# A change to a kernel

A Trainium2 kernel in raw Bass for eight cores. Each change is traced through the code before it is run; then its result is given, and at the end why.

## The inputs

From the reference program:

~~~python
D_MODEL = 1024
BATCH = 4
SEQ = 4096
DEPTH = 4
DEC_BATCH = 8
DEC_SEQ = 32
PAST_LEN = 2048
CHUNK = 64
N_MIXERS = 4
EXPAND = 2
D_INNER = EXPAND * D_MODEL
MLP_BLOCK = 128
MLP_GROUPS = 8
MLP_GROUP_W = D_INNER // MLP_GROUPS
SCONV_W = 3
CCONV_W = 31
POOL_WINDOWS = (2, 4, 8, 16)
POOL_GROUPS = len(POOL_WINDOWS)
POOL_GROUP_W = D_INNER // POOL_GROUPS
POOL_HIST = max(POOL_WINDOWS) - 1
EPS = 1e-6
kernel_name = "hybrid_streaming_encoder_step"
def setup_inputs(seed: int = 0) -> dict:
    key = jax.random.key(seed)
    ks = jax.random.split(key, 32)
    f32 = jnp.float32
    D, E = D_MODEL, D_INNER
    def nrm(k, shape, scale=1.0):
        return jax.random.normal(k, shape, f32) * scale
    return {
        "x_prompt": nrm(ks[0], (BATCH, SEQ, D)),
        "x_sample": nrm(ks[1], (DEC_BATCH, DEC_SEQ, D)),
        "state_conv_b": nrm(ks[2], (DEC_BATCH, SCONV_W - 1, E)),
        "state_conv_c": nrm(ks[3], (DEC_BATCH, CCONV_W - 1, E), 0.5),
        "state_pool_d": nrm(ks[4], (DEC_BATCH, POOL_HIST, E)),
        "c_prompt": nrm(ks[5], (BATCH, D)),
        "c_sample": nrm(ks[6], (DEC_BATCH, D)),
        "w_ada": nrm(ks[7], (DEPTH, D, 3 * D), 0.5 * D ** -0.5),
        "b_ada": nrm(ks[8], (DEPTH, 3 * D), 0.02),
        "g_norm": 1.0 + nrm(ks[9], (DEPTH, D), 0.02),
        "w_in_a": nrm(ks[10], (D, 3 * E), D ** -0.5),
        "ln_a_g": 1.0 + nrm(ks[11], (E,), 0.02),
        "ln_a_b": nrm(ks[12], (E,), 0.02),
        "w_s_a": nrm(ks[13], (MLP_GROUPS, MLP_BLOCK, MLP_BLOCK), MLP_BLOCK ** -0.5),
        "b_s_a": 1.0 + nrm(ks[14], (MLP_GROUPS, MLP_BLOCK), 0.02),
        "w_out_a": nrm(ks[15], (E, D), E ** -0.5),
        "w_in_b": nrm(ks[16], (D, 4 * E), D ** -0.5),
        "w_conv_b": nrm(ks[17], (SCONV_W, E), SCONV_W ** -0.5),
        "w_out_b": nrm(ks[18], (E, D), E ** -0.5),
        "w_in_c": nrm(ks[19], (D, 3 * E), D ** -0.5),
        "w_conv_c": nrm(ks[20], (CCONV_W, E), CCONV_W ** -0.5),
        "b_conv_c": nrm(ks[21], (E,), 0.02),
        "ln_c_g": 1.0 + nrm(ks[22], (E,), 0.02),
        "ln_c_b": nrm(ks[23], (E,), 0.02),
        "w_out_c": nrm(ks[24], (E, D), E ** -0.5),
        "w_in_d": nrm(ks[25], (D, 2 * E), D ** -0.5),
        "w_pool_d": nrm(ks[26], (POOL_GROUPS, POOL_GROUP_W, POOL_GROUP_W), POOL_GROUP_W ** -0.5),
        "scale_pool_d": 1.0 + nrm(ks[27], (E,), 0.1),
        "w_out_d": nrm(ks[28], (E, D), E ** -0.5),
        "g_final": 1.0 + nrm(ks[29], (D,), 0.02),
    }
~~~

## The kernel

This version passes the check below. Parts that the changes do not touch are left out, as marked.

~~~python
import numpy as np
import concourse.bass as bass
import concourse.mybir as mybir
from concourse.bass_utils import run_bass_kernel_spmd
F32 = mybir.dt.float32
BF16 = mybir.dt.bfloat16
ALU = mybir.AluOpType
AF = mybir.ActivationFunctionType
AX = mybir.AxisListType.X
XY = mybir.AxisListType.XY
D = 1024
E = 2048
EPS = 1e-6
HALO = 50
# ... lines 15 to 29 stand in the diff
CST = [("c", 16), ("gn", 32), ("bada", 96), ("gf", 8), ("maskc", 1), ("invc", 64), ("prm", 128), ("st", 16 * 47)]
CST_OFF = {}
_o = 0
for _n, _w in CST:
    CST_OFF[_n] = (_o, _w)
    _o += _w
CST_W = _o
CST_HEAD = 16 + 32 + 96
def span(g, late):
    o = LATE if g == 0 and late else 0
    return HOFF[g] + o, NCOL[g] - o
def v3(v, a):
    return v.rearrange("p (a b) -> p a b", a=a)
def eorder(l):
    return [e for e in range(16) if e not in LAST[l]] + list(LAST[l])
class Signal:
    def __init__(self, nc, name, known):
        self.sem = nc.alloc_semaphore(name)
        self.n = 0
        self.at = {}
        self.known = known.get(name, {})
    def tick(self, *key, by=1):
        self.n += by
        self.at[key] = self.n
        return by
    def __getitem__(self, key):
        return self.known.get(key if isinstance(key, tuple) else (key,), 1)
class Pair:
    def __init__(self, known):
        self.turn = 0
        self.slot = {}
        self.out = {}
        self.held = {}
        self.known = known
    def take(self, key):
        self.turn ^= 1
        self.slot[key] = self.turn
        before = self.held.get(self.turn)
        self.held[self.turn] = key
        return self.turn, before
    def of(self, key):
        return self.known["slot"].get(key, 0)
    def emptied(self, key, signals):
# ... lines 73 to 76 left out
        self.sem = [nc.alloc_semaphore("ring_%d" % i) for i in range(NSLOT)]
# ... lines 78 to 88 left out
        free, place, count, after, k = list(range(NSLOT)), {}, [0] * NSLOT, {}, 0
# ... lines 90 to 112 left out
def build_program(known):
# ... lines 114 to 147 left out
    ps = Pair(known["psum"])
# ... lines 149 to 204 left out
    PS = nc.alloc_psum_tensor("ps", [128, 4096], F32)[:, :]
# ... lines 206 to 210 left out
    def ring_ap(spec):
        i = ring.slot(spec)
        return ringT[:, i * 2048:(i + 1) * 2048]
    def whole(g, sl, late=False):
        return PSB[:, 3 * sl:3 * sl + 3, 0:span(g, late)[1] // 3]
    def pieces(g, sl, late=False):
        W = span(g, late)[1] // 3
        if g == 0:
            return [(PSB[:, 3 * sl:3 * sl + 3, 0:W], 0, span(0, late)[1], 3, 0)]
        t = NPA - 2 * W
        return [(PSB[:, 3 * sl:3 * sl + 2, 0:W], 0, 2 * W, 2, 0),
                (PSB[:, 3 * sl + 2, 0:t], 2 * W, t, 1, 0),
                (PSB[:, 3 * sl + 2, t:t + 32], NPA, 32, 1, 1)]
    def shp(ap, nb):
        return v3(ap, nb) if nb > 1 else ap
    def norm_of(l, g):
        gn, ln = (1, l) if g == 0 else (0, l + 1)
        return gn, ln, 1 if l == 2 else 0
    def norm_span(g, l):
        c0 = 0 if (l == 0 and g == 0) else span(g, l > 2)[0]
        n = XCOL[g] - c0
        return c0, n, n // 3
    def apply_plan(lag):
        return {4: (0, 1, 2), 5: (3, 4), 6: (5, 6), 7: (7,)} if lag else {3: (0,), 4: (1, 2), 5: (3, 4), 6: (5, 6), 7: (7,)}
    RB, QD = 0, 1152
    SCR = {0: 2560, 1: 6528, 3: 8000}
    GV, VN, JK, GBC, WR, LB, RBB, RBS, BBS = 0, 3072, 4096, 4608, 7680, 8192, 8448, 9472, 2048
    W32 = v3(tf(6656, 1024), 8)
    rs_f, rss_f = tf(VN, 1024), tf(JK, 256)
    biasL, biasR, biasRS = tb(LB, 512), tb(RBB, 2048), tb(RBS, 512)
    vn = tb(VN, 2048)
    wr = v3(tb(WR, 1024), 8)
    gbc = tf(GBC, 2048)
    outb = outP[2].rearrange("p a b -> p (a b)").bitcast(BF16)
    gvs, vns, wrs = wrep.bitcast(F32), outb[:, 0:512], v3(outb[:, 512:576], 2)
    w32s = v3(histG.rearrange("p a b -> p (a b)").bitcast(F32)[:, 0:64], 2)
    SO = 24
    fx = stat[:, 0:16]
    wrepT = v3(wrep, 16)
    def blocks0(g):
        if g == 0:
            return [(0, 0, HALO, XTRA)] + [(128 + 128 * i, HALO + 128 * i, 128, 0) for i in range(8)]
        return [(128 * i, 128 * i, 128, 0) for i in range(8)]
# ... lines 254 to 260 stand in the diff
        return base, base + 1088, base + 2176
    SIG, GB, RBUF, WD, SQ, YB = 0, (1088, 1664), (2240, 4480), (6720, 7232), 7744, (8320, 8896)
    ZS = [576 * i for i in range(6)]
    MEAN, RST, TT, FM, FV = 4544, 5632, (3456, 6720, 7808), 8896, 9280
    def geo2(g):
        NI = NCOL[g]
        NC = span(g, True)[1]
        WB = NC if g == 0 else NC + 30
        return NI, NC, NI - NC, NC // 2, WB // 2, WB // 2 + 12
    def even_odd(G, a, n, nb=1):
        return v3(G, 2)[:, :, a // 2:(a + n) // 2].rearrange("p r (b m) -> p b r m", b=nb)
    def pairs(ap, nb=1):
        if nb > 1 and len(ap.shape) == 3:
            return ap.rearrange("p b (m r) -> p b r m", r=2)
        return ap.rearrange("p (b m r) -> p b r m", b=nb, r=2)
    def conv_parts(WC):
        n1 = 352
        n2 = WC - n1
        return [(0, 0, 0, n1, 0), (0, 1, 0, n2, n1), (1, 2, 0, n1, 0), (1, 1, n2, n2, n1)]
    def conv_taps(ci):
        return tb(WD[ci], 1024)
    FOLDS = ((3, 2), (1, 0))
    def fold_specs(q):
        return [("pool", q), ("wT", 2 * q), ("wT", 2 * q + 1)], [("fold", 2 * q), ("fold", 2 * q + 1)]
    PV, SM, DL, PD, H3 = (0, 1152, 2304), (3456, 4608), (5760, 6848), 16, 15
    CORDER3 = [c for gq in (3, 2, 1, 0) for c in range(4 * gq, 4 * gq + 4)]
    pooled = tf(8512, 512)
    WL = NCOL[1] // 3
    QL = WL // 4
    sd_l, bd_l, mk_l = tf(1600, QL), tf(1728, WL), tf(2112, 4)
    def sq_l(d):
        return tb(2176 + 192 * d, WL)
    def tensor(h):
        bank = {}
        def weights(spec):
            ring.ask(spec)
            h.wait_ge(ring.sem[ring.slot(spec)], ring.landed(spec))
            return ring_ap(spec)
        def slot(key):
            sl, before = ps.take(key)
            if before is not None:
                h.wait_ge(*ps.emptied(before, signals))
            return sl
# ... lines 304 to 313 left out
        def inproj(key, g, w, ci, late=False):
            sl = slot(key)
            pr, W = in_pairs(g, w, ci, late)
            steps(sl, W, pr).then_inc(pe.sem, pe.tick(*key))
        def inproj_pair(l, keys, g, ws, late=False):
            sls, before = zip(*[ps.take(k) for k in keys])
            for lo, hi in ((0, HEAD_K), (HEAD_K, 8)):
# ... lines 321 to 379 left out
        def phase0(g):
            for it in range(8):
                spec = ("in0", it, g)
                if it == 0:
                    inproj_pair(0, [("u", g, 0), ("u", g, 1)], g, [(spec, 0), (spec, 1)])
                else:
                    w = v3(weights(spec), 8)
                    for ci in range(2):
                        inproj(("u", g, 2 * it + ci), g, w, ci)
                ring.drop(spec, pe.n)
                ada_hook(0, g, it)
# ... lines 391 to 394 left out
            nb = len(blocks)
            first_bank = notes["first_bank"][g] = 0 if ps.turn == 1 else 4
            def front(bi, nqs):
                hc = blocks[bi][0]
                b0 = first_bank if bi == 0 else 0
                for nq in nqs:
# ... lines 401 to 408 left out
                    for kh in range(2):
# ... lines 410 to 414 left out
                        if bi == nb - 1:
# ... lines 416 to 423 left out
            def back(bi):
# ... lines 425 to 429 left out
                else:
                    h.wait_ge(dve.sem, dve["mix", g, bi - 1, 3])
                if g == 1 and bi == 3:
                    h.wait_ge(dve.sem, dve["s8"])
                if g == 1 and bi == 4:
                    h.wait_ge(dve.sem, dve["mix", 1, "s", 3])
                mix_bias(bi, no, w0, biasR)
                for bk_ in range(4):
                    if bk_ % 2 == 0:
                        h.wait_ge(dve.sem, dve["vn", g, bi, bk_ // 2])
                    if bk_ == 0:
                        h.wait_ge(act.sem, act["wr", g, bi])
                    pv = v3(PSB[:, 4 + bk_, :], 4)
                    for i in range(4):
                        cc = bk_ * 4 + i
                        ins = h.matmul(pv[:, i, 0:no], lhsT=vn[0:128, cc * 128:(cc + 1) * 128], rhs=wr[0:128, cc // 2, w0:w0 + no],
                                       start=False, stop=True, skip_group_check=True)
                    ins.then_inc(pe.sem, pe.tick("mix", g, bi, bk_))
            def sample_front():
                h.wait_ge(act.sem, act["vg", 1, 2, 1])
                for kc in range(8):
                    for nq in range(4):
                        ins = h.matmul(PSB[32 * nq:32 * nq + 32, 2, :], lhsT=hT[:, kc, NPA:NPA + 32], rhs=v3(ring_ap(vspec[nq * 2 + kc // 4]), 4)[:, kc % 4, :],
                                       start=(kc == 0), stop=(kc == 7), skip_group_check=True)
                ins.then_inc(pe.sem, pe.tick("sv"))
            def sample_stats():
                h.wait_ge(dve.sem, dve["mix", 1, 2, 3])
                h.wait_ge(act.sem, act["ssq"])
                h.matmul(PSB[:, 7, 0:2], lhsT=qsum, rhs=stat[:, SO:SO + 2], start=True, stop=True).then_inc(pe.sem, pe.tick("sst"))
            def sample_back():
                h.wait_ge(dve.sem, dve["mix", 1, 3, 3])
                mix_bias("s", 32, 0, biasRS)
                h.wait_ge(dve.sem, dve["vns", 3])
                h.wait_ge(act.sem, act["wrs"])
                for i in range(4):
                    for bk_ in range(4):
                        r = 32 * bk_
                        ins = h.matmul(v3(PSB[:, 4 + bk_, :], 4)[:, i, 0:32], lhsT=vns[r:r + 32, i * 128:(i + 1) * 128], rhs=wrs[r:r + 32, i // 2, :],
                                       start=False, stop=True, skip_group_check=True)
                ins.then_inc(pe.sem, pe.tick("mix", 1, "s", 3))
            for bi in range(nb):
                front(bi, (0, 1))
                if g == 1 and bi == 4:
                    sample_stats()
                if g == 1 and bi == 5:
                    sample_back()
                front(bi, (2, 3))
                if bi:
                    back(bi - 1)
                if g == 1 and bi == 2:
                    sample_front()
            ada_hook(0, g, 8)
            ps.turn = 1
            ps.held = {}
            h.wait_ge(act.sem, act["vg", g, nb - 1, 1])
            for it in range(8):
# ... lines 486 to 495 stand in the diff
                ada_hook(0, g, 9 + it)
        def phase1(g):
            for it in range(8):
                specs = [("in1", b * 8 + it, g) for b in (1, 2, 3, 0)]
                for sp in specs:
                    ring.ask(sp)
                if it == 0:
                    inproj_pair(1, [("cg", g, 0), ("hv", g, 0)], g, [(specs[0], 0), (specs[1], 0)])
                for ci in range(2):
                    c = 2 * it + ci
                    for j, nm in enumerate(("cg", "hv", "z1", "bg")):
                        if c or j > 1:
                            w = weights(specs[j]) if ci == 0 else ring_ap(specs[j])
                            inproj((nm, g, c), g, v3(w, 8), ci)
                for sp, nm in zip(specs, ("cg", "hv", "z1", "bg")):
                    ring.drop(sp, pe.at[nm, g, 2 * it + 1])
                ada_hook(1, g, it)
        def fold(q, k):
            wspec, ospec = fold_specs(q)
            if k == 0:
                for sp in wspec:
                    weights(sp)
                for sp in ospec:
                    ring.ask(sp)
            wp = v3(ring_ap(wspec[0]), 4)
            sl = slot(("fold", q, k))
            for u in range(2):
                d = 2 * k + u
                for cc in range(4):
                    ins = h.matmul(PSB[:, 3 * sl + u, :], lhsT=v3(ring_ap(wspec[1 + cc // 2]), 2)[:, cc % 2, d * 128:(d + 1) * 128], rhs=wp[:, cc, :],
                                   start=(cc == 0), stop=(cc == 3))
            if k == 0:
                for fi in range(4):
                    for cc in range(4):
                        ins = h.matmul(PSB[:, 3 * sl + 2, 16 * fi:16 * fi + 15], lhsT=wp[:, cc, fi * 128:(fi + 1) * 128], rhs=hist3[:, 4 * q + cc, :],
                                       start=(cc == 0), stop=(cc == 3))
            ins.then_inc(pe.sem, pe.tick("fold", q, k))
            if k == 3:
                for sp in wspec + ospec:
                    ring.drop(sp, pe.n)
        def phase2(g):
            NI, NC, CO, HC, WC, RW = geo2(g)
            W = NC // 3
# ... lines 539 to 551 left out
                ins.then_inc(pe.sem, pe.tick("cv", g, c))
            def sums(c):
                h.wait_ge(act.sem, act["sq2", g, c])
                for src, b in ((ysT[:, c, 0:NC], 6), (tb(SQ, NC), 7)):
                    for q in range(3):
                        ins = h.matmul(PSB[32 * q:32 * q + 32, b, 0:W], lhsT=onesE, rhs=src[:, q * W:(q + 1) * W],
                                       start=(c == 0), stop=(c == 15), skip_group_check=True)
                ins.then_inc(pe.sem, pe.tick("sum2", g, c))
            def ztile(c):
                spec = ("in2", 16 + c // 2, g)
                w = v3(weights(spec) if c % 2 == 0 else ring_ap(spec), 8)
                inproj(("z2", g, c), g, w, c % 2, late=True)
                if c % 2:
                    ring.drop(spec, pe.n)
            def bcast(nm, src_o, sig, val):
                sl = slot((nm, g))
                h.wait_ge(sig.sem, val)
                for q in range(3):
                    ins = h.matmul(PSB[:, 3 * sl + q, 0:W], lhsT=sel[32 * q:32 * q + 32, :], rhs=tf(src_o, W)[32 * q:32 * q + 32, :],
                                   start=True, stop=True)
                ins.then_inc(pe.sem, pe.tick(nm, g))
            for i in range(16):
                specs = [("in2", i // 2, g), ("in2", 8 + i // 2, g)]
                for sp in specs:
                    ring.ask(sp)
                if i == 0:
                    inproj_pair(2, [("ag", g, 0), ("a", g, 0)], g, [(specs[1], 0), (specs[0], 0)])
                else:
                    for nm, sp in (("ag", specs[1]), ("a", specs[0])):
                        w = weights(sp) if i % 2 == 0 else ring_ap(sp)
                        inproj((nm, g, i), g, v3(w, 8), i % 2)
                if i % 2 == 1:
                    for sp, nm in zip(specs, ("a", "ag")):
                        ring.drop(sp, pe.at[nm, g, i])
                    ada_hook(2, g, i // 2)
                if i >= 2:
                    conv(i - 2)
                if i >= 5:
                    sums(i - 5)
            qa, qb = FOLDS[g]
            conv(14)
            ztile(0)
            sums(11)
# ... lines 595 to 603 stand in the diff
            ztile(2)
            sums(15)
            ztile(3)
            bcast("mean", FM, dve, dve["mean", g])
            ztile(4)
            fold(qb, 0)
            bcast("rstd", FV, act, act["root2", g])
            ztile(5)
            for c in range(2, 16):
                if c + 4 < 16:
                    ztile(c + 4)
                    ada_hook(2, g, c + 4)
                    if c + 4 in (7, 9, 11):
                        fold(qb, (c - 1) // 2)
        def phase3(g):
            for j, c in enumerate(CORDER3):
                specs = [("wpv", c // 2, g), ("in3", 8 + c // 2, g)]
                for sp in specs:
                    ring.ask(sp)
                if j == 0:
                    inproj_pair(3, [("pv", g, c), ("z3", g, c)], g, [(sp, c % 2) for sp in specs], True)
                else:
                    for nm, sp in (("pv", specs[0]), ("z3", specs[1])):
                        w = weights(sp) if j % 2 == 0 else ring_ap(sp)
                        inproj((nm, g, c), g, v3(w, 8), c % 2, late=True)
                if j % 2 == 1:
                    for sp, nm in zip(specs, ("pv", "z3")):
                        ring.drop(sp, pe.at[nm, g, c])
                    ada_hook(3, g, j // 2)
                    if g == 1 and j // 2 in (2, 4):
                        pooled_rows(j // 2 // 2 - 1)
        def pooled_rows(p):
            specs = [("in3", 4 * p + q) for q in range(4)]
            ws = [v3(weights(sp), 8) for sp in specs]
            h.wait_ge(dve.sem, dve["tail"])
            for kc in range(8):
                for q in range(4):
                    ins = h.matmul(PSB[32 * q:32 * q + 32, 6 + p, 0:256], lhsT=sc32[:, kc, :], rhs=ws[q][:, kc, :],
                                   start=(kc == 0), stop=(kc == 7), skip_group_check=True)
            ins.then_inc(pe.sem, pe.tick("rows", p))
            for sp in specs:
                ring.drop(sp, pe.n)
        def out_phase(l, g):
# ... lines 647 to 655 left out
            for lo, hi in zip(CUTS[l], CUTS[l][1:]):
# ... lines 657 to 752 left out
    def scalar(h):
# ... lines 754 to 758 left out
        def root(g, l):
            q96 = tf(QD, norm_span(g, l)[2])[0:96, :]
            h.wait_ge(dve.sem, dve["rec", g, l])
            h.activation(out=q96, in_=q96, func=AF.Sqrt).then_inc(act.sem, act.tick("root", g, l))
        def bc_out(g, l):
            _, n, W = norm_span(g, l)
            sl = ps.of(("nbc", g, l))
            h.wait_ge(pe.sem, pe["nbc", g, l])
            h.activation(out=v3(tf(RB, n), 3), in_=PSB[:, 3 * sl:3 * sl + 3, 0:W], func=AF.Copy).then_inc(act.sem, act.tick("bc", g, l))
            ps.out[("nbc", g, l)] = ("act", act.n)
        def ada_out(l, part, scr):
            h.wait_ge(pe.sem, pe["ada", l, part])
            h.activation(out=tf(scr, 256), in_=PSB[:, 6, 0:256], func=AF.Copy).then_inc(act.sem, act.tick("ada", l, part))
        def ada_hook(l, g, i):
            tab = ADA.get((l, g), {})
            if i in tab:
                ada_out(*tab[i], SCR[l])
        def phase0(g):
            for c in range(16):
                sl = ps.of(("u", g, c))
                h.wait_ge(pe.sem, pe["u", g, c])
                h.activation(out=v3(ysT[:, c, 0:NCOL[g]], 3), in_=whole(g, sl), func=AF.Gelu).then_inc(act.sem, act.tick("u", g, c))
                ps.out[("u", g, c)] = ("act", act.n)
                if c % 2:
                    ada_hook(0, g, c // 2)
            nb = len(blocks0(g))
            first_bank = known["first_bank"].get(g, 0)
            def front(bi):
                so = (bi % 2) * 10
                b0 = first_bank if bi == 0 else 0
                for hf in range(2):
                    gv = gvh(bi, hf)
                    if g == 0 and bi == 0 and hf == 0:
                        h.wait_ge(dve.sem, dve["biasL"])
                    if 2 * bi + hf >= 3:
                        h.wait_ge(dve.sem, dve[("vn", g) + divmod(2 * bi + hf - 3, 2)])
                    h.wait_ge(pe.sem, pe["v", g, bi, 2 * hf + 1, 1])
                    if hf:
                        h.wait_ge(act.sem, act.n)
                    h.activation(out=gv, in_=PS[:, b0 * 512 + hf * 1024:b0 * 512 + (hf + 1) * 1024], func=AF.Gelu,
                                 accum_out=stat[:, so + hf:so + hf + 1]).then_inc(act.sem, act.tick("vg", g, bi, hf))
                    if g == 0 and bi == 0 and hf == 0:
                        h.wait_ge(dve.sem, dve["lo", "s"])
# ... lines 802 to 807 stand in the diff
                    h.wait_ge(pe.sem, pe["mix", g, bi - 1, 3])
                h.activation(out=wr, in_=W32, func=AF.Copy, scale=stat[:, (bi % 2) * 10 + 6:(bi % 2) * 10 + 7]).then_inc(act.sem, act.tick("wr", g, bi))
            def sample_front():
                h.wait_ge(pe.sem, pe["sv"])
                h.activation(out=gvs, in_=PSB[:, 2, :], func=AF.Gelu, accum_out=stat[:, SO:SO + 1]).then_inc(act.sem, act.tick("sg"))
                h.wait_ge(act.sem, act.n)
                h.activation(out=tb(JK, 512), in_=gvs, func=AF.Square, accum_out=stat[:, SO + 1:SO + 2]).then_inc(act.sem, act.tick("ssq"))
            def sample_scale():
                h.wait_ge(landing("wss"), 64)
                h.wait_ge(pool.sem, pool["rsS"])
                h.activation(out=wrs, in_=w32s, func=AF.Copy, scale=stat[:, SO + 6:SO + 7]).then_inc(act.sem, act.tick("wrs"))
# ... lines 819 to 830 stand in the diff
            for c in range(16):
                z, nz = zt0(g, c)
# ... lines 833 to 843 stand in the diff
            NC = NCOL[g]
            for c in range(16):
                CG = cut1(c)[0]
                sl = ps.of(("cg", g, c))
                if c >= 2:
                    h.wait_ge(dve.sem, dve["ys", 1, g, c - 2])
                h.wait_ge(pe.sem, pe["cg", g, c])
                h.activation(out=v3(tf(CG, NC), 3), in_=whole(g, sl), func=AF.Copy).then_inc(act.sem, act.tick("cg", g, c))
                ps.out[("cg", g, c)] = ("act", act.n)
                sl = ps.of(("z1", g, c))
                h.wait_ge(pe.sem, pe["z1", g, c])
                h.activation(out=v3(ysT[:, c, 0:NC], 3), in_=whole(g, sl), func=AF.Silu).then_inc(act.sem, act.tick("z1", g, c))
                ps.out[("z1", g, c)] = ("act", act.n)
                if c % 2:
                    ada_hook(1, g, c // 2)
        def phase2(g):
            NI, NC, CO, HC, WC, RW = geo2(g)
            W = NC // 3
            def sigmoid(c):
                sl = ps.of(("ag", g, c))
                if c:
                    h.wait_ge(dve.sem, dve["glu" if g else "gl", g, c - 1])
                h.wait_ge(pe.sem, pe["ag", g, c])
                h.activation(out=v3(tf(SIG, NI), 3), in_=whole(g, sl), func=AF.Sigmoid).then_inc(act.sem, act.tick("sig", g, c))
                ps.out[("ag", g, c)] = ("act", act.n)
            def square2(c):
                ci = c % 2
                h.wait_ge(landing("back%d" % ci), 32 * (8 * g + c // 2 + 1))
                if c:
                    h.wait_ge(pe.sem, pe["sum2", g, c - 1])
                h.activation(out=tb(SQ, NC), in_=ysT[:, c, 0:NC], func=AF.Square).then_inc(act.sem, act.tick("sq2", g, c))
            def conv_out(c):
                ci = c % 2
                sl = ps.of(("cv", g, c))
                Y = v3(tb(YB[ci], 2 * HC), 2)
                if 8 * g + c // 2:
                    h.wait_ge(landing("back%d" % ci), 32 * (8 * g + c // 2))
                h.wait_ge(pe.sem, pe["cv", g, c])
                for hf, bk_, at, n, m0 in conv_parts(WC):
                    segs = [(0, n, m0)] if g == 0 or m0 == 0 else [(0, NPA // 2 - m0, m0), (n - 16, 16, NPA // 2)]
                    for o, k, d in segs:
                        h.activation(out=Y[:, hf, d:d + k], in_=PSB[:, 3 * sl + bk_, at + o:at + o + k], func=AF.Identity,
                                     bias=prmT[:, c, (3, 7)[hf]:(3, 7)[hf] + 1]).then_inc(act.sem, act.tick("cv", g, c))
                ps.out[("cv", g, c)] = ("act", act.n)
            def z_out(c):
                sl = ps.of(("z2", g, c))
                if c >= 6:
                    h.wait_ge(dve.sem, dve["ys", 2, g, c - 6])
                h.wait_ge(pe.sem, pe["z2", g, c])
                h.activation(out=v3(tb(ZS[c % 6], NC), 3), in_=whole(g, sl, True), func=AF.Silu).then_inc(act.sem, act.tick("z2", g, c))
                ps.out[("z2", g, c)] = ("act", act.n)
            def bc2(nm, dst):
                sl = ps.of((nm, g))
                h.wait_ge(pe.sem, pe[nm, g])
                h.activation(out=v3(tf(dst, NC), 3), in_=PSB[:, 3 * sl:3 * sl + 3, 0:W], func=AF.Copy).then_inc(act.sem, act.tick(nm, g))
                ps.out[(nm, g)] = ("act", act.n)
            def norm_silu(c):
                t = tf(TT[c % 3], NC)
                h.wait_ge(dve.sem, dve["n2", g, c])
                h.activation(out=ysT[:, c, 0:NC].rearrange("p (m r) -> p r m", r=2), in_=v3(t, 2), func=AF.Silu,
                             scale=prmT[:, c, 4:5], bias=prmT[:, c, 5:6]).then_inc(act.sem, act.tick("n2", g, c))
            def fold_out(q, k):
                sl = ps.of(("fold", q, k))
                h.wait_ge(pe.sem, pe["fold", q, k])
                for hf in range(2):
                    o = v3(ring_ap(("fold", 2 * q + hf)), 8)[:, 2 * k:2 * k + 2, :]
                    h.activation(out=o, in_=PSB[:, 3 * sl:3 * sl + 2, 256 * hf:256 * hf + 256], func=AF.Copy).then_inc(act.sem, act.tick("fold", q, k, hf))
                ps.out[("fold", q, k)] = ("act", act.n)
            for i in range(16):
                sigmoid(i)
                if i % 2:
                    ada_hook(2, g, i // 2)
                if i >= 5:
                    square2(i - 5)
                if i >= 2:
                    conv_out(i - 2)
            qa, qb = FOLDS[g]
            conv_out(14)
# ... lines 922 to 933 stand in the diff
            h.activation(out=tf(FV, W)[0:96, :], in_=tf(FV, W)[0:96, :], func=AF.Sqrt).then_inc(act.sem, act.tick("root2", g))
            warm(AF.Silu, ("z2", g))
            z_out(4)
            bc2("rstd", RST)
            norm_silu(0)
            z_out(5)
            norm_silu(1)
            for c in range(2, 16):
                if c + 4 < 16:
                    z_out(c + 4)
                    ada_hook(2, g, c + 4)
                    if c + 4 in (7, 9, 11):
                        fold_out(qb, (c - 1) // 2)
                norm_silu(c)
        def phase3(g):
            NC = span(g, True)[1]
            wd = H3 + (NC if g == 0 else NC + H3)
            for j, c in enumerate(CORDER3):
                pv = tf(PV[j % 3], PD + wd)[:, PD:PD + wd]
                if j < 3:
                    h.wait_ge(dve.sem, dve["pad", g, j])
                else:
                    h.wait_ge(dve.sem, dve["dl", g, j - 3])
                if g == 1:
                    h.activation(out=pv[:, 0:H3], in_=outP[3][:, c, :], func=AF.Copy).then_inc(act.sem, act.tick("hist", c))
                    h.activation(out=pv[:, H3 + NPA:2 * H3 + NPA], in_=stT[:, c, HS[3]:HS[3] + H3], func=AF.Copy).then_inc(act.sem, act.tick("hist", c, 1))
                sl = ps.of(("pv", g, c))
                h.wait_ge(pe.sem, pe["pv", g, c])
                for src, cc, n, nb, smp in pieces(g, sl, True):
                    h.activation(out=shp(pv[:, H3 + cc + smp * H3:H3 + cc + smp * H3 + n], nb), in_=src, func=AF.Copy).then_inc(act.sem, act.tick("pv", g, c))
                ps.out[("pv", g, c)] = ("act", act.n)
                sl = ps.of(("z3", g, c))
                h.wait_ge(pe.sem, pe["z3", g, c])
                h.activation(out=v3(ysT[:, c, 0:NC], 3), in_=whole(g, sl, True), func=AF.Silu).then_inc(act.sem, act.tick("ys3z", g, c))
                ps.out[("z3", g, c)] = ("act", act.n)
                if j % 2:
                    ada_hook(3, g, j // 2)
                    if g == 1 and j // 2 in (2, 4):
                        p = j // 2 // 2 - 1
                        h.wait_ge(pe.sem, pe["rows", p])
                        h.activation(out=pooled[:, 256 * p:256 * p + 256], in_=PSB[:, 6 + p, 0:256], func=AF.Copy).then_inc(act.sem, act.tick("rows", p))
        def out_phase(l, g):
            gn, ln, lag = norm_of(l, g)
# ... lines 977 to 1028 left out
    def vector(h):
# ... lines 1030 to 1119 left out
        def phase0(g):
            blocks = blocks0(g)
            nb = len(blocks)
            for it in range(8):
                if g == 0 and it == 0:
                    mix_bias()
                ada_hook(0, g, it)
            def row_stats(bi):
# ... lines 1128 to 1138 left out
                for hf in range(2):
                    h.scalar_tensor_tensor(out=vn[:, hf * 1024:(hf + 1) * 1024], in0=gvh(bi, hf), scalar=st(3), in1=gbc[:, hf * 1024:(hf + 1) * 1024],
                                           op0=ALU.subtract, op1=ALU.mult).then_inc(dve.sem, dve.tick("vn", g, bi, hf))
            def gate_u(key, oc, no):
                for bk_ in range(4):
                    y = ysT[:, 4 * bk_:4 * bk_ + 4, oc:oc + no]
                    h.wait_ge(pe.sem, pe["mix", g, key, bk_] if key != "s" else pe["mix", 1, "s", 3])
                    h.tensor_tensor(out=y, in0=v3(PSB[:, 4 + bk_, :], 4)[:, :, 0:no], in1=y, op=ALU.mult).then_inc(dve.sem, dve.tick("mix", g, key, bk_))
            def back(bi):
                gate_u(bi, blocks[bi][1], blocks[bi][2])
            def sample_stats():
                st = lambda i: stat[:, SO + i:SO + i + 1]
                h.wait_ge(pe.sem, pe["sst"])
                h.tensor_scalar(out=st(3), in0=PSB[:, 7, 0:1], scalar1=1.0 / E, scalar2=None, op0=ALU.mult).then_inc(dve.sem, dve.tick("s3"))
                h.tensor_scalar(out=st(8), in0=PSB[:, 7, 1:2], scalar1=1.0 / E, scalar2=EPS, op0=ALU.mult, op1=ALU.add).then_inc(dve.sem, dve.tick("s8"))
                h.wait_ge(dve.sem, dve["s3"])
                h.tensor_scalar(out=st(4), in0=st(3), scalar1=st(3), scalar2=None, op0=ALU.mult).then_inc(dve.sem, dve.tick("s4"))
                h.wait_ge(dve.sem, dve.n)
                h.tensor_scalar(out=st(5), in0=st(8), scalar1=st(4), scalar2=None, op0=ALU.subtract).then_inc(dve.sem, dve.tick("s5"))
                for q in range(4):
                    r = slice(32 * q, 32 * q + 32)
                    h.scalar_tensor_tensor(out=vns[r, :], in0=gvs[r, :], scalar=stat[r, SO + 3:SO + 4], in1=gbc[r, 512 * q:512 * q + 512],
                                           op0=ALU.subtract, op1=ALU.mult).then_inc(dve.sem, dve.tick("vns", q))
            def vrows_work():
                h.wait_ge(pool.sem, pool["rsS"])
                h.tensor_scalar(out=gvs, in0=gvs, scalar1=stat[:, SO + 3:SO + 4], scalar2=stat[:, SO + 6:SO + 7],
                                op0=ALU.subtract, op1=ALU.mult).then_inc(dve.sem, dve.tick("vr0"))
                for q in range(4):
                    r = slice(32 * q, 32 * q + 32)
                    h.wait_ge(dve.sem, dve.n)
                    h.tensor_tensor(out=gvs[r, :], in0=gvs[r, :], in1=gbc[r, 512 * q:512 * q + 512], op=ALU.mult).then_inc(dve.sem, dve.tick("vr1", q))
                h.wait_ge(landing("lnb"), 64)
                h.wait_ge(dve.sem, dve.n)
                h.tensor_tensor(out=gvs, in0=gvs, in1=tf(BBS, 512), op=ALU.add).then_inc(dve.sem, dve.tick("vrows"))
            for bi in range(nb):
                if g == 1 and bi == 4:
                    sample_stats()
                if g == 1 and bi == 5:
                    gate_u("s", NPA, 32)
                if bi == nb - 1:
                    row_stats(bi - 1)
                if bi:
                    back(bi - 1)
                if bi != nb - 2:
                    row_stats(bi)
# ... lines 1184 to 1194 stand in the diff
                    vrows_work()
                if c % 2:
                    ada_hook(0, g, 9 + c // 2)
        def phase1(g):
            NC = NCOL[g]
            H = 2
            wd = NC if g == 0 else NC + H
            for c in range(16):
                CG, P, AC = cut1(c)
                p, a = tf(P, 1088), tf(AC, 1088)
                if g == 0:
                    h.memset(p[:, 0:H], 0.0).then_inc(dve.sem, dve.tick("p0", g, c))
                else:
                    h.tensor_copy(out=p[:, 0:H], in_=outP[1][:, c, :]).then_inc(dve.sem, dve.tick("ph", g, c))
                    h.tensor_copy(out=p[:, H + NPA:2 * H + NPA], in_=stT[:, c, 0:H]).then_inc(dve.sem, dve.tick("p0", g, c))
                sl = ps.of(("hv", g, c))
                h.wait_ge(act.sem, act["cg", g, c])
                h.wait_ge(pe.sem, pe["hv", g, c])
                for src, cc, n, nb, smp in pieces(g, sl):
                    h.tensor_tensor(out=shp(p[:, H + cc + smp * H:H + cc + smp * H + n], nb), in0=shp(tf(CG + cc, n), nb), in1=src,
                                    op=ALU.mult).then_inc(dve.sem, dve.tick("hv", g, c))
                ps.out[("hv", g, c)] = ("dve", dve.n)
                if g == 0:
                    if c == 0:
                        h.wait_ge(landing("cst1"), 16)
                    h.wait_ge(dve.sem, dve.n)
                    h.tensor_scalar_mul(out=p[:, HALO:HALO + H], in0=p[:, HALO:HALO + H], scalar1=maskc[:, 0:1]).then_inc(dve.sem, dve.tick("pm", g, c))
                    h.wait_ge(dve.sem, dve.n)
                    h.tensor_copy(out=outP[1][:, c, :], in_=p[:, NC:NC + H]).then_inc(dve.sem, dve.tick("pt", g, c))
                else:
                    h.wait_ge(dve.sem, dve.n)
                    h.tensor_copy(out=outP[1][:, c, :], in_=p[:, NPA:NPA + H]).then_inc(dve.sem, dve.tick("cb_p", c))
                    h.tensor_copy(out=outS[1][:, c, :], in_=p[:, NC + H:NC + 2 * H]).then_inc(dve.sem, dve.tick("cb_s", c))
                h.tensor_scalar_mul(out=a[:, 0:wd], in0=p[:, 2:2 + wd], scalar1=prmT[:, c, 2:3]).then_inc(dve.sem, dve.tick("t2", g, c))
                for k in (1, 0):
                    h.wait_ge(dve.sem, dve.n)
                    h.scalar_tensor_tensor(out=a[:, 0:wd], in0=p[:, k:k + wd], scalar=prmT[:, c, k:k + 1], in1=a[:, 0:wd],
                                           op0=ALU.mult, op1=ALU.add).then_inc(dve.sem, dve.tick("tap", g, c, k))
                sl = ps.of(("bg", g, c))
                h.wait_ge(pe.sem, pe["bg", g, c])
                h.wait_ge(dve.sem, dve.n)
                for src, cc, n, nb, smp in pieces(g, sl):
                    h.tensor_tensor(out=shp(tf(CG + cc, n), nb), in0=shp(a[:, cc + smp * H:cc + smp * H + n], nb), in1=src,
# ... lines 1238 to 1244 left out
        def phase2(g):
# ... lines 1246 to 1252 left out
            def glu(c):
# ... lines 1254 to 1267 left out
                for src, cc, n, nb, smp in pieces(g, sl):
                    h.tensor_tensor(out=even_odd(G, H + cc + smp * H, n, nb), in0=pairs(tf(SIG + cc, n), nb), in1=pairs(src, nb),
# ... lines 1270 to 1359 left out
        def phase3(g):
            NC = span(g, True)[1]
            HL = HALO - LATE
# ... lines 1363 to 1510 left out
    def gpsimd(h):
# ... lines 1512 to 1526 left out
        def phase0(g):
            for it in range(8):
                refill(("in0", it, g))
                ada_hook(0, g, it)
            nb = len(blocks0(g))
# ... lines 1532 to 1535 left out
            for bi in range(nb):
# ... lines 1537 to 1539 left out
                if bi == nb - 1:
# ... lines 1541 to 1545 left out
                if bi != nb - 2:
                    rsqrt(bi)
            for it in range(8):
                refill(("in0", 16 + it, g))
                ada_hook(0, g, 9 + it)
        def phase1(g):
            for it in range(8):
                for b in (1, 2, 3, 0):
                    refill(("in1", b * 8 + it, g))
                if g == 0 and it == 0:
                    h.wait_ge(landing("vrows"), 64)
                    h.dma_start(out=wrep, in_=wrep_d).then_inc(landing("wrep"), 16)
                ada_hook(1, g, it)
# ... lines 1559 to 1569 left out
        def phase2(g):
            NI, NC, CO, HC, WC, RW = geo2(g)
            def ztile(c):
                if c % 2:
                    refill(("in2", 16 + c // 2, g))
# ... lines 1575 to 1591 left out
            ztile(0)
            ztile(1)
            fold_end(qa)
            for c in range(2, 6):
                ztile(c)
            for c in range(2, 16):
                if c + 4 < 16:
                    ztile(c + 4)
# ... lines 1600 to 1625 left out
    def sync(h):
        def phase0(g):
# ... lines 1628 to 1640 left out
            else:
                h.wait_ge(dve.sem, dve["vn", 1, 7, 1])
# ... lines 1643 to 1803 left out
~~~

## The check

Each version is built for the chip and then run in the instruction-level simulator with its race detector on. The run must end, and the outputs must be finite and agree with the reference within bounds. A version can fail by a data race, a semaphore race, a deadlock, NaN or inf, wrong values, a read of memory that it has not written, or a refusal by the build. The simulator fills memory that was never written with NaN and refuses most reads of bytes that still belong to an earlier tile.

## Change 1, to the kernel above

~~~diff
--- before.py
+++ after.py
@@ -15,15 +15,15 @@
 XTRA = 128 - HALO
 NPA = 1024
 NCOL = (HALO + NPA, NPA + 32)
-LATE = 18
+LATE = 30
 HOFF = (XTRA, 0)
 XCOL = (XTRA + NCOL[0], NCOL[1])
-HEAD_K = 6
+HEAD_K = 4
 NSLOT = 8
 GW = 1120
 HIST = {1: 2, 2: 30, 3: 15}
 HS = {1: 0, 2: 2, 3: 32}
-CUTS = {0: (0, 12, 16), 1: (0, 12, 16), 2: (0, 8, 11, 13, 16), 3: (0, 12, 16)}
+CUTS = {0: (0, 10, 16), 1: (0, 10, 16), 2: (0, 8, 11, 13, 16), 3: (0, 10, 16)}
 LAST = {0: (12, 13, 14, 15), 1: (12, 13, 14, 15), 2: (12, 13, 14, 15), 3: (0, 1, 2, 3)}
 ADA = {(0, 0): {12: (0, 2)}, (0, 1): {1: (1, 0), 3: (1, 1)}, (1, 0): {1: (1, 2), 3: (2, 2), 5: (2, 0)},
        (1, 1): {1: (2, 1), 3: (3, 0), 5: (3, 1)}, (3, 0): {3: (3, 2)}}
@@ -254,7 +254,7 @@
     def gvh(bi, hf):
         return tf(GV + ((2 * bi + hf) % 3) * 1024, 1024)
     def zt0(g, c):
-        t = [0, 576, 1152, 1728] if g == 0 else [6656, RBB, RBB + 544]
+        t = [0, 576, 1152, 1728] if g == 0 else [1056, 528, 0]
         return tb(t[c % len(t)], NCOL[g]), len(t)
     def cut1(c):
         base = (c % 2) * 3264
@@ -486,10 +486,14 @@
                 spec = ("in0", 16 + it, g)
                 w = v3(weights(spec), 8)
                 for ci in range(2):
-                    if it == 1 and ci == 0:
+                    c = 2 * it + ci
+                    if c == 1:
+                        h.wait_ge(dve.sem, dve["mix", g, nb - 2, 1])
+                    if c == 4:
                         h.wait_ge(dve.sem, dve["mix", g, nb - 1, 1])
-                    inproj(("z0", g, 2 * it + ci), g, w, ci)
-                    if it + ci == 0:
+                    inproj(("z0", g, c), g, w, ci)
+                    if c == 2:
+                        h.wait_ge(act.sem, act["z0", g, 1])
                         back(nb - 1)
                         ps.turn = 1
                 ring.drop(spec, pe.n)
@@ -595,9 +599,9 @@
             fold(qa, 0)
             sums(12)
             fold(qa, 1)
+            ztile(1)
             conv(15)
             fold(qa, 2)
-            ztile(1)
             sums(13)
             fold(qa, 3)
             sums(14)
@@ -802,6 +806,8 @@
                     h.wait_ge(act.sem, act.n)
                     h.activation(out=tb(JK, 1024), in_=gv, func=AF.Square,
                                  accum_out=stat[:, so + 2 + hf * 6:so + 3 + hf * 6]).then_inc(act.sem, act.tick("vsq", g, bi, hf))
+                    if bi == nb - 1 and hf == 0:
+                        scale_w(bi - 1)
             def scale_w(bi):
                 h.wait_ge(pool.sem, pool["rs", g, bi])
                 if bi:
@@ -819,12 +825,10 @@
             for bi in range(nb):
                 if g == 1 and bi == 4:
                     sample_scale()
-                if bi == nb - 1:
-                    scale_w(bi - 1)
                 front(bi)
                 if g == 1 and bi == 2:
                     sample_front()
-                if bi != nb - 2:
+                if bi < nb - 2:
                     scale_w(bi)
                 if bi == nb - 1:
                     warm(AF.Silu, ("z0", g))
@@ -833,11 +837,13 @@
                 sl = ps.of(("z0", g, c))
                 if c >= nz:
                     h.wait_ge(dve.sem, dve["ys", 0, g, c - nz])
-                if c == 0:
-                    h.wait_ge(act.sem, act["wr", g, nb - 1])
+                if c < 2:
+                    h.wait_ge(dve.sem, dve["vn", g, nb - 2 + c, 1])
                 h.wait_ge(pe.sem, pe["z0", g, c])
                 h.activation(out=v3(z, 3), in_=whole(g, sl), func=AF.Silu).then_inc(act.sem, act.tick("z0", g, c))
                 ps.out[("z0", g, c)] = ("act", act.n)
+                if c == 0:
+                    scale_w(nb - 1)
                 if c % 2:
                     ada_hook(0, g, 9 + c // 2)
         def phase1(g):
@@ -922,12 +928,12 @@
             square2(11)
             z_out(0)
             square2(12)
+            square2(13)
+            z_out(1)
             conv_out(15)
-            z_out(1)
-            square2(13)
             square2(14)
+            square2(15)
             z_out(2)
-            square2(15)
             z_out(3)
             bc2("mean", MEAN)
             h.wait_ge(dve.sem, dve["var", g])
@@ -1184,11 +1190,11 @@
             ada_hook(0, g, 8)
             for c in range(16):
                 z, _ = zt0(g, c)
-                if c == 1:
-                    h.wait_ge(dve.sem, dve["mix", g, nb - 1, 0])
+                if c == 3:
+                    h.wait_ge(dve.sem, dve["mix", g, nb - 1, 3])
                 h.wait_ge(act.sem, act["z0", g, c])
                 h.tensor_tensor(out=ysT[:, c, 0:NCOL[g]], in0=ysT[:, c, 0:NCOL[g]], in1=z, op=ALU.mult).then_inc(dve.sem, dve.tick("ys", 0, g, c))
-                if c == 0:
+                if c == 2:
                     h.wait_ge(dve.sem, dve.n)
                     back(nb - 1)
                 if g == 1 and c == 4:
~~~

### Trace

1. Hunks in order.
 - Constants: `LATE` 18→30, `HEAD_K` 6→4, first `CUTS` boundary 12→10 for layers 0, 1 and 3.
 - `zt0`, g=1: z tiles move from float offsets 6656/8448/8992 to 1056/528/0.
 - PE tail of phase 0: c=1 waits on mix(nb-2,1), c=4 on mix(nb-1,1). `back(nb-1)` moves to after c=2, behind ACT z0(1).
 - PE phase 2: `ztile(1)` goes before `conv(15)`.
 - ACT phase 0: `scale_w(nb-2)` moves into `front(nb-1)`, `scale_w(nb-1)` to after z0(0); z0(0) and z0(1) wait on vn.
 - ACT phase 2: `square2(13)` and `z_out(1)` go before `conv_out(15)`, `square2(15)` before `z_out(2)`.
 - DVE: `back(nb-1)` comes after ys c=2, and c=3 waits on mix(nb-1,3).

2. Widths with `LATE` 30. `span(0,True)` gives 1074-30 = 1044 columns from 78+30 = 108. 1044/3 = 348, even. `geo2(0)`: NC=1044, CO=30, HC=WC=522, RW=534. `conv_parts(522)`: n1=352, n2=170, and the last part ends at 340 of 512 fp32 in its bank. Phase 3 has wd = 15+1044 = 1059, starting at PD=16 in a 1152-float buffer. All fit.

3. Is the halo still deep enough? The layer 1 convolution spoils columns 0 and 1. The layer 2 convolution needs 30 earlier columns, so column 32 is its first clean output. Layer 3 pooling at column 50 reaches back to 35. 35 ≥ 32 and 35 ≥ 30, so the dropped columns never reach a kept output. The left pad inside `glu` stands in omitted lines.

4. `HEAD_K` 4 splits the pair into (0,4) and (4,8), still covering all eight kc. `CUTS` (0,10,16) still covers 16 chunks. The waits behind both are not printed; nothing printed assumes 6 or 12.

5. z tiles against `gvh`. Slots are 1024 floats at index (2bi+hf)%3.
 - g=0, nb=9: z0(0) is 0..537, slot 0, index 15 = (7,1), and it waits on vn(7,1). z0(1) is 576..1113, slots 0 and 1, index 16 = (8,0), and it waits on vn(8,1). Later tiles follow.
 - g=1, nb=8: z0(0) is 1056..1584, slot 1, index 13 = (6,1), wait vn(6,1). z0(1) is 528..1056, touching slot 0, index 15 = (7,1), wait vn(7,1). z0(2) is 0..528.
 
 `BBS` is 2048..2560, clear of 1584. W32 (6656) and biasR (8448) are no longer overwritten, which the delayed `scale_w(nb-1)` and `back(nb-1)` need. The vn waits cover every old reader.

6. Could later writers meet the g=1 tiles? `root` at QD=1152 waits `dve["rec", g, l]`. If that tick lies in the out phase after ys(15), the DVE count covers all z reads. `bc_out` at RB=0 waits on PE after that. g=0 tiles already lay at 0..2265. Phase 1 CG waits on `pe["cg", g, 0]`, whose input needs the normalised result. The omitted out phase allows no more detail.

7. PSUM slots. `ps.turn = 1`, held empty: c0→slot 0 (banks 0-2), c1→slot 1 (3-5), c2→slot 0 after z0(0) is emptied. Banks 0-3 are free after `act["vg", g, nb-1, 1]`; banks 4 and 5 after mix(nb-2,1). `back(nb-1)` writes 4-7 after act z0(1) and mix(nb-2,3). Turn is reset to 1: c3→0 after z0(2), c4→1 after mix(nb-1,1), …, c15→0, the old final parity. No collision here.

8. Bank 6 deserves another look: `ADA` (0,0) has hook 12, after it=3, and `ada_out` reads `PSB[:, 6, 0:256]`. Is DVE mix(nb-1,2) ordered before that matmul? At c=7 PE has waited for z0(5), which waits on ys(1). Formerly ys(1) followed `back(nb-1)`; now it precedes it. The printed PE waits give only mix(nb-1,1). The PE `ada_hook` body with its own waits is omitted, so the point remains open and is the main doubt. In time, four whole projections separate the two.

9. Is the DVE arithmetic unchanged? ys(0..2) multiply all columns by z before the last block's mix multiplies them; the product commutes and only bf16 rounding order differs. `back` follows `h.wait_ge(dve.sem, dve.n)`, and c=3 waits on mix(nb-1,3). For ys(0), mix(nb-2) precedes `row_stats(nb-1)`, whose vn reads `st(3)` just made. The Trainium skill (VectorE) says such a read needs a semaphore; the lines holding it are omitted.

10. Cycle in phase 0? In `front(nb-1)`, `scale_w(nb-2)` waits on pool rs(nb-2) and PE mix(nb-3,3); the old order met both without front(nb-1). hf=1 then waits on vn(nb-2,0), earlier than DVE `back(nb-2)`. PE `back(nb-2)` gets wr(nb-2) from that copy. ACT then runs z0(0), `scale_w(nb-1)` (PE mix(nb-2,3), already issued), z0(1). PE c2 needs z0(0); `back(nb-1)` needs wr(nb-1), z0(1) and vn. DVE `back` needs ys(2), hence PE c2. PE c4 needs that DVE read, while ACT z0(3) needs only ys(0) at g=1. The chain runs forward, no cycle. The stat parities of nb-1 and nb-2 differ by 10 columns.

11. Phase 2 slots: cv14 s', z2(0) s, fold0 s', fold1 s, z2(1) s', cv15 s, fold2 s', fold3 s. z2(1) needs fold0 emptied, fold2 needs z_out(1), fold3 needs `conv_out(15)`. ACT `square2(13)` needs sums(12), which PE issues before fold1. `square2(14)` needs sums(13), after fold2, fed by z_out(1), already past. `square2(15)` needs sums(14), after fold3, fed by conv_out(15), already past. Each wait is met by earlier work.

12. Bytes of the earlier z_out(1): ZS[1] is 576..1104, overlapping SIG and GB[0] (1088..1104). cv14 waited for the slot of a(15), which `glu(15)` empties after reading SIG. GB[0] holds c=14; conv(14) precedes z2(1) on PE and needs its copied data. GB[1] at 1664 is untouched. ZS[2] reaches 1680, but z_out(2) stays after conv_out(15).

13. `square2(13)` waits on back1 ≥ 32·(8g+7), and `conv_out(15)` waits on the same value; no new increment arises. SQ is guarded by sums(12).

14. Weighing. The riskiest printed access is z0 reuse of banks 4-5 and of the gv slots; `dve["mix", g, nb - 2, 1]`, `act["z0", g, 1]`, `dve["mix", g, nb - 1, 1]` at c=4 and the vn waits close it. Bank 6 at hook 12 could be an unordered access if the omitted hook has no wait of its own. No printed line establishes a fault, so the forecast is a pass, with a data race as the main alternative.

Verdict before the run: it passes the check (chance of passing: 64 in 100).

### Result

The version failed with a data race.

~~~text
PsumBankConflict: PSUM bank conflict (core 0): PE WRITE(ps) and the earlier DVE READ(ps) both use PSUM bank 6, partitions 0-31, and nothing orders them: the earlier instruction is DVE instruction #172 and engine PE is only synchronized with DVE instructions through #171.
Prior Instruction I-19129 : DVE TensorTensor out=[dt.bfloat16@ysT_set+9538:[[17184, 128], [1074, 4], [1, 128]]] in=[dt.float32@ps_set+3072:[[4096, 128], [1, 512]], dt.bfloat16@ysT_set+9538:[[17184, 128], [1074, 4], [1, 128]]] op=AluOpType.mult  update:S[dve]++1
Current Instruction I-1373 :  PE Matmult out=[dt.float32@ps_set+3072:[[4096, 32], [1, 256]]] in=[dt.bfloat16@ring_set+8192:[[16384, 128], [1, 256]], dt.bfloat16@sc32_set:[[256, 128], [1, 32]]] start_tensor_calc=True stop_tensor_calc=False tile_size=(128, 32) tile_position=(0, 0) 
~~~

## Trying a fix

Step 8 found this fault. DVE #172 is `mix(nb-1,2)` reading bank 6; PE, synchronized through #171, has only `mix(nb-1,1)` when the hook 12 matmul writes there. The repair must supply the bank 6 read's count before that hook; a wait beside it leaves c=4 to c=7 alone.

~~~diff
--- before.py
+++ after.py
@@ -498,4 +498,6 @@
                         ps.turn = 1
                 ring.drop(spec, pe.n)
+                if it == 3:
+                    h.wait_ge(dve.sem, dve["mix", g, nb - 1, 2])
                 ada_hook(0, g, 9 + it)
         def phase1(g):
~~~

The new wait orders DVE's bank 6 read before every matmul of hook 12. It adds no increment and takes no slot. It cannot close a cycle: PE has already issued `back(nb-1)` and z0(2), which are what DVE needs to reach that read. The remaining risk is a second fault that this one hid, in the left-out lines that use `LATE`, `HEAD_K` or `CUTS`, or in the moved phase 2 work. A pass is more likely than not. Chance of passing: 82 in 100.

The patched version passed the check.

The pass confirms that the missing order was the bank 6 read before hook 12, whose PE body stands in left-out lines; the patched version was not run on a chip. It cures the fault and keeps every hunk of the change. The wait also runs at g=1, where `ADA` has no hook 12, so it adds order there that no printed line needs. By the printed order, raising the index of the c=4 wait to 2 would also supply the count, but earlier; that version was not run.

## Why change 1 failed

The rule comes from the Trainium skill's PSUM page: a TensorE write and a VectorE read of one bank and quadrant must be ordered by a semaphore. Before the change ys(1) followed `back(nb-1)`, so the slot wait at c=7, through ACT's z0(5), covered all four bank reads. The skill says hardware does not arbitrate such overlap but raises `PSUM_COLLISION`, so the hazard is real on a chip.

The trace in hindsight. Step 8 found the pair and the lost cover, then left it at "the point remains open" and added "In time, four whole projections separate the two". Elapsed work is no order. Step 14 then forecast a pass on "No printed line establishes a fault", which assumed that the hook might carry its own wait.

The diff takes away the only visible order to that read and adds none, which deserved the higher weight. Step 7's "No collision here" holds for the accesses it lists, the projections in banks 0 to 5 and the writes of `back(nb-1)`; it does not reach the hook's write of bank 6. The patched version passed with one added wait, so no second fault was hidden behind the first in this check.

To carry over. When a change moves a PSUM read later in one engine's stream, recheck every later writer of those banks that was covered only through a neighbouring instruction's count, and do not count intervening work as an order.
